# Redistribution of the per-rank expert-output sum over TensorE, ScalarE and VectorE in the kernel's tail, with new places for the diagonal weight matrices

A Trainium2 kernel in raw Bass, reviewed for correctness before it was run.

## The reference

~~~python
import math
import jax, jax.numpy as jnp
from jax import lax
import numpy as np
D_MODEL = 1024
BATCH = 1
SEQ = 512
DEPTH = 1
DEC_BATCH = 1
DEC_SEQ = 64
PAST_LEN = 256
CHUNK = 64
Q_BLOCK = 128
A_QK_DIM = 64
A_V_DIM = 2 * A_QK_DIM
A_HEADS = D_MODEL // 256
A_WIDTH = A_HEADS * A_V_DIM
B_DIM = 64
B_HEADS = D_MODEL // 128
B_WIDTH = B_HEADS * B_DIM
MIX_WIDTH = A_WIDTH + B_WIDTH
IN_SPLITS = [A_WIDTH, 2 * A_WIDTH, 3 * A_WIDTH, 3 * A_WIDTH + B_WIDTH, 3 * A_WIDTH + 2 * B_WIDTH]
IN_COLS = 3 * A_WIDTH + 3 * B_WIDTH
N_EXPERTS = 64
TOP_K = 6
N_GROUPS = 8
TOPK_GROUPS = 4
EXPERTS_PER_GROUP = N_EXPERTS // N_GROUPS
D_EXPERT = D_MODEL // 4
D_SHARED = D_MODEL // 4
ROUTED_SCALE = 2.5
EPS = 1e-6
NEG_INF = -1e30
kernel_name = "hymba_diffattn_stickbreak_moe_adaln_stream_step"
def rms(x):
    xf = x.astype(jnp.float32)
    y = xf * lax.rsqrt(jnp.mean(xf * xf, axis=-1, keepdims=True) + EPS)
    return y.astype(x.dtype)
def lambda_init_of(layer):
    return 0.8 - 0.6 * math.exp(-0.3 * layer)
def alibi_slopes():
    return jnp.exp2(-8.0 * (jnp.arange(A_HEADS, dtype=jnp.float32) + 1.0) / A_HEADS)
def diff_attention(q, k, v, qpos, kpos, lam):
    s = jnp.einsum('bqhmd,bkhmd->bmhqk', q, k).astype(jnp.float32) * (A_QK_DIM ** -0.5)
    dist = jnp.abs(qpos[:, None] - kpos[None, :]).astype(jnp.float32)
    bias = -alibi_slopes()[:, None, None] * dist
    visible = (kpos[None, :] // CHUNK) <= (qpos[:, None] // CHUNK)
    s = jnp.where(visible, s + bias, NEG_INF)
    p = jax.nn.softmax(s, axis=-1)
    w = p[:, 0] - lam * p[:, 1]
    return jnp.einsum('bhqk,bkhd->bqhd', w.astype(v.dtype), v)
def stick_breaking(q, k, v, qpos, kpos):
    z = jnp.einsum('bqhd,bkhd->bhqk', q, k).astype(jnp.float32) * (B_DIM ** -0.5)
    before = kpos[None, :] < qpos[:, None]
    log_keep = jnp.where(before, jax.nn.log_sigmoid(-z), 0.0)
    rev = lax.cumsum(log_keep, axis=3, reverse=True)
    after = jnp.concatenate([rev[..., 1:], jnp.zeros_like(rev[..., :1])], axis=-1)
    a = jnp.where(before, jnp.exp(jax.nn.log_sigmoid(z) + after), 0.0)
    return jnp.einsum('bhqk,bkhd->bqhd', a.astype(v.dtype), v)
def sweep_queries(fn, q, qpos):
    b, t = q.shape[:2]
    if t % Q_BLOCK != 0 or t <= Q_BLOCK:
        return fn(q, qpos)
    nb = t // Q_BLOCK
    qb = jnp.moveaxis(q.reshape((b, nb, Q_BLOCK) + q.shape[2:]), 1, 0)
    pb = qpos.reshape(nb, Q_BLOCK)
    out = lax.map(lambda blk: fn(blk[0], blk[1]), (qb, pb))
    out = jnp.moveaxis(out, 0, 1)
    return out.reshape((b, t) + out.shape[3:])
def moe_ffn(h, p):
    t = h.shape[0]
    scores = jax.nn.sigmoid((h @ p['w_router']).astype(jnp.float32))
    sel = scores + p['b_router'].astype(jnp.float32)
    group_score = lax.top_k(sel.reshape(t, N_GROUPS, EXPERTS_PER_GROUP), 2)[0].sum(-1)
    _, gidx = lax.top_k(group_score, TOPK_GROUPS)
    gkeep = jnp.any(gidx[..., None] == jnp.arange(N_GROUPS), axis=-2)
    sel = jnp.where(jnp.repeat(gkeep, EXPERTS_PER_GROUP, axis=-1), sel, NEG_INF)
    _, eidx = lax.top_k(sel, TOP_K)
    wts = jnp.take_along_axis(scores, eidx, axis=-1)
    wts = wts / jnp.sum(wts, axis=-1, keepdims=True) * ROUTED_SCALE
    comb = jnp.sum((eidx[..., None] == jnp.arange(N_EXPERTS)) * wts[..., None], axis=-2)
    g = jnp.einsum('td,edf->tef', h, p['w_gate'])
    u = jnp.einsum('td,edf->tef', h, p['w_up'])
    a = jax.nn.silu(g) * u * comb[..., None].astype(h.dtype)
    routed = jnp.einsum('tef,efd->td', a, p['w_down'])
    shared = (jax.nn.silu(h @ p['w_sg']) * (h @ p['w_su'])) @ p['w_sd']
    return routed + shared
def trunk_layer(x, c, past, layer, p):
    b, t, _ = x.shape
    mod = jax.nn.silu(c) @ p['w_ada'] + p['b_ada']
    sh1, sc1, g1, sh2, sc2, g2 = jnp.split(mod, 6, axis=-1)
    h = rms(x) * (1 + sc1[:, None]) + sh1[:, None]
    proj = h @ p['w_in']
    qa, ka, va, qb, kb, vb = jnp.split(proj, IN_SPLITS, axis=-1)
    ka = ka.reshape(b, t, A_HEADS, 2 * A_QK_DIM)
    va = va.reshape(b, t, A_HEADS, A_V_DIM)
    kb = kb.reshape(b, t, B_HEADS, B_DIM)
    vb = vb.reshape(b, t, B_HEADS, B_DIM)
    new_rows = (ka, va, kb, vb)
    if past is None:
        pos0 = 0
        ka_all, va_all, kb_all, vb_all = ka, va, kb, vb
    else:
        pk_a, pv_a, pk_b, pv_b = past
        pos0 = pk_a.shape[1]
        ka_all = jnp.concatenate([pk_a, ka], axis=1)
        va_all = jnp.concatenate([pv_a, va], axis=1)
        kb_all = jnp.concatenate([pk_b, kb], axis=1)
        vb_all = jnp.concatenate([pv_b, vb], axis=1)
    qpos = pos0 + jnp.arange(t, dtype=jnp.int32)
    kpos = jnp.arange(pos0 + t, dtype=jnp.int32)
    lam_init = lambda_init_of(layer)
    lp = p['lam'].astype(jnp.float32)
    lam = jnp.exp(jnp.sum(lp[0] * lp[1])) - jnp.exp(jnp.sum(lp[2] * lp[3])) + lam_init
    qa5 = qa.reshape(b, t, A_HEADS, 2, A_QK_DIM)
    ka5 = ka_all.reshape(b, pos0 + t, A_HEADS, 2, A_QK_DIM)
    oa = sweep_queries(lambda qq, pp: diff_attention(qq, ka5, va_all, pp, kpos, lam), qa5, qpos)
    oa = rms(oa) * p['g_sub_a'] * (1.0 - lam_init)
    qb4 = qb.reshape(b, t, B_HEADS, B_DIM)
    ob = sweep_queries(lambda qq, pp: stick_breaking(qq, kb_all, vb_all, pp, kpos), qb4, qpos)
    ob = rms(ob) * p['g_sub_b']
    o = jnp.concatenate([oa.reshape(b, t, A_WIDTH), ob.reshape(b, t, B_WIDTH)], axis=-1) @ p['w_out']
    x = x + g1[:, None] * o
    h2 = rms(x) * (1 + sc2[:, None]) + sh2[:, None]
    x = x + g2[:, None] * lax.map(lambda hs: moe_ffn(hs, p), h2)
    return x, new_rows
def setup_inputs(seed: int = 0) -> dict:
    key = jax.random.key(seed)
    ks = jax.random.split(key, 26)
    f32 = jnp.float32
    nrm = lambda k, shape, s: jax.random.normal(k, shape, f32) * s
    d = D_MODEL
    return {
        'x_prompt': nrm(ks[0], (BATCH, SEQ, d), 1.0),
        'x_sample': nrm(ks[1], (DEC_BATCH, DEC_SEQ, d), 1.0),
        'cache_a_k': nrm(ks[2], (DEPTH, DEC_BATCH, PAST_LEN, A_HEADS, 2 * A_QK_DIM), 1.0),
        'cache_a_v': nrm(ks[3], (DEPTH, DEC_BATCH, PAST_LEN, A_HEADS, A_V_DIM), 1.0),
        'cache_b_k': nrm(ks[4], (DEPTH, DEC_BATCH, PAST_LEN, B_HEADS, B_DIM), 1.0),
        'cache_b_v': nrm(ks[5], (DEPTH, DEC_BATCH, PAST_LEN, B_HEADS, B_DIM), 1.0),
        'c_prompt': nrm(ks[6], (BATCH, d), 1.0),
        'c_sample': nrm(ks[7], (DEC_BATCH, d), 1.0),
        'w_ada': nrm(ks[8], (DEPTH, d, 6 * d), 0.5 * d ** -0.5),
        'b_ada': nrm(ks[9], (DEPTH, 6 * d), 0.02),
        'w_in': nrm(ks[10], (DEPTH, d, IN_COLS), d ** -0.5),
        'lam_params': nrm(ks[11], (DEPTH, 4, A_QK_DIM), 0.1),
        'g_sub_a': 1.0 + nrm(ks[12], (DEPTH, A_V_DIM), 0.02),
        'g_sub_b': 1.0 + nrm(ks[13], (DEPTH, B_DIM), 0.02),
        'w_out': nrm(ks[14], (DEPTH, MIX_WIDTH, d), MIX_WIDTH ** -0.5),
        'w_router': nrm(ks[15], (DEPTH, d, N_EXPERTS), d ** -0.5),
        'b_router': nrm(ks[16], (DEPTH, N_EXPERTS), 0.01),
        'w_gate': nrm(ks[17], (DEPTH, N_EXPERTS, d, D_EXPERT), d ** -0.5),
        'w_up': nrm(ks[18], (DEPTH, N_EXPERTS, d, D_EXPERT), d ** -0.5),
        'w_down': nrm(ks[19], (DEPTH, N_EXPERTS, D_EXPERT, d), D_EXPERT ** -0.5),
        'w_shared_gate': nrm(ks[20], (DEPTH, d, D_SHARED), d ** -0.5),
        'w_shared_up': nrm(ks[21], (DEPTH, d, D_SHARED), d ** -0.5),
        'w_shared_down': nrm(ks[22], (DEPTH, D_SHARED, d), D_SHARED ** -0.5),
        'g_final': 1.0 + nrm(ks[23], (d,), 0.02),
    }
def reference(x_prompt, x_sample, cache_a_k, cache_a_v, cache_b_k, cache_b_v, c_prompt, c_sample,
              w_ada, b_ada, w_in, lam_params, g_sub_a, g_sub_b, w_out, w_router, b_router,
              w_gate, w_up, w_down, w_shared_gate, w_shared_up, w_shared_down, g_final):
    xp, xs = x_prompt, x_sample
    rows_p, rows_s = [], []
    for l in range(DEPTH):
        p = {'w_ada': w_ada[l], 'b_ada': b_ada[l], 'w_in': w_in[l], 'lam': lam_params[l],
             'g_sub_a': g_sub_a[l], 'g_sub_b': g_sub_b[l], 'w_out': w_out[l],
             'w_router': w_router[l], 'b_router': b_router[l], 'w_gate': w_gate[l],
             'w_up': w_up[l], 'w_down': w_down[l], 'w_sg': w_shared_gate[l],
             'w_su': w_shared_up[l], 'w_sd': w_shared_down[l]}
        xp, rp = trunk_layer(xp, c_prompt, None, l, p)
        xs, rs = trunk_layer(xs, c_sample, (cache_a_k[l], cache_a_v[l], cache_b_k[l], cache_b_v[l]), l, p)
        rows_p.append(rp)
        rows_s.append(rs)
    y_prompt = rms(xp) * g_final
    y_sample = rms(xs) * g_final
    new_a_k_p = jnp.stack([r[0] for r in rows_p])
    new_a_v_p = jnp.stack([r[1] for r in rows_p])
    new_b_k_p = jnp.stack([r[2] for r in rows_p])
    new_b_v_p = jnp.stack([r[3] for r in rows_p])
    new_a_k_s = jnp.stack([r[0] for r in rows_s])
    new_a_v_s = jnp.stack([r[1] for r in rows_s])
    new_b_k_s = jnp.stack([r[2] for r in rows_s])
    new_b_v_s = jnp.stack([r[3] for r in rows_s])
    return (y_prompt, y_sample, new_a_k_p, new_a_v_p, new_b_k_p, new_b_v_p, new_a_k_s, new_a_v_s, new_b_k_s, new_b_v_s)
_drawn_inputs = setup_inputs
def setup_inputs(seed=0):
    import zlib
    import numpy as np
    out = dict(_drawn_inputs(seed))
    spreads = {}
    factors = {'cache_b_k': 3.176, 'g_sub_a': 4.39, 'g_sub_b': 3.524, 'g_final': 2.908}
    for name, (base, spread) in spreads.items():
        noise = np.random.default_rng([zlib.crc32(name.encode()), seed]).standard_normal(out[name].shape)
        drawn = base * np.exp(spread * noise) if base else spread * noise
        out[name] = __import__('jax').numpy.asarray(drawn.astype(out[name].dtype))
    for name, factor in factors.items():
        out[name] = (out[name] * factor).astype(out[name].dtype)
    return out
~~~

## The kernel before

This version passed the check below.

Parts that the change does not touch are left out, as marked.

~~~python
from contextlib import ExitStack
import concourse.bass as bass
from concourse import mybir
F32 = mybir.dt.float32
I32 = mybir.dt.int32
U32 = mybir.dt.uint32
ALU = mybir.AluOpType
ACT = mybir.ActivationFunctionType
AX = mybir.AxisListType.X
P = 128
D = 1024
KC = D // P
TP, TS = 512, 64
T = TP + TS
TH = T // 2
NT = TP // P + 1
ROWS = [P, P, P, P, TS]
PAST = 256
PT = PAST // P
HA, HB = 4, 8
DB = 64
NE, NG, EG = 64, 8, 8
TOPK, TOPG = 6, 4
FE = 256
EPS = 1e-6
BIG = 1e30
LAM0 = 0.8 - 0.6
ADA_FIRST = 4
SLOT = 64
NI = NE + T * TOPK // SLOT
IC = NI + 4
YK = 8
ON_PE = [(5, 4, 3, 2), (5, 4, 3, 2), (5, 4, 3), (5, 4, 3)]
NONE = 1 << 14
def build(nc, x_prompt, x_sample, cache_a_k, cache_a_v, cache_b_k, cache_b_v, c_prompt, c_sample, w_ada, b_ada,
          w_in, lam_params, g_sub_a, g_sub_b, w_out, w_router, b_router, w_gate, w_up, w_down, w_sg, w_su, w_sd,
          g_final, y_prompt, y_sample, ak_p, av_p, bk_p, bv_p, ak_s, av_s, bk_s, bv_s):
    ctx = ExitStack()
    with ctx:
        sem = lambda name: ctx.enter_context(nc.semaphore(name))
        N_ARENA = 53000
        arena = ctx.enter_context(nc.sbuf_tensor("arena", [P, N_ARENA], F32))
        bank = [ctx.enter_context(nc.psum_tensor(f"bank{i}", [P, 512], F32)) for i in range(8)]
        top = [0]
        def take(n):
            top[0] += n
            assert top[0] <= N_ARENA, top[0]
            return top[0] - n
        def at(base, *shape, dt=F32):
            n = 1
# ... lines 51 to 57 left out
            elif len(shape) == 3:
                v = v.rearrange("p (a b c) -> p a b c", b=shape[1], c=shape[2])
            return v
        G_OUT = 6 + 12 - ADA_FIRST
        a_x = take(NT * D)
# ... lines 63 to 66 left out
        X = at(a_x, NT, D)
        HT = at(a_h, KC, T)
        OA = at(a_h, NT, D)
        RING = [at(a_ring + 4096 * i, KC, 512) for i in range(3)]
        QT = at(a_att, KC, T)
        OT = QT
        a_kt = a_att + KC * T
        KT = at(a_kt, KC, T)
        a_ckt = a_kt + KC * T
        CKT = at(a_ckt, KC, PAST)
        a_v = a_ckt + KC * PAST
        V = at(a_v, NT, D)
        XN = V
        TC = [at(a_v + 4 * TH * i, 4, TH) for i in range(4)]
        SB = [at(a_ckt, 4, 256), at(a_ckt + 1024, 4, 256), at(a_v + NT * D, 4, 256)]
        UB = [at(a_tmp + 3584 + TH * c, TH) for c in range(2)]
        WB = [at(a_tmp + 3584 + TH * (2 + c), TH) for c in range(2)]
        QK = [(QT, 0, -DB ** -0.5), (KT, 0, 1.0), (QT, 4, DB ** -0.5), (KT, 4, 1.0)]
        CV = at(a_v + NT * D, PT, D)
        BIAS = at(a_tmp, HA, 512)
        KO = [at(a_tmp + o, 512) for o in (2048, 2560, 3072, 5632, 6144, 6656)]
        CK = at(a_tmp + 3584, PT, D)
        a_keep = take(1536)
        SE = [at(a_tmp + 3584, 2, 512), at(a_tmp + 4608, 2, 512), at(a_keep, 2, 512)]
        JUNK = SE[2].rearrange("p a b -> p (a b)")
        WT = at(a_tmp + 5632, 2, 512)
        LK = at(a_tmp, 2, 1536)
        LS = [at(a_tmp + 6144 + 384 * i, 3, P) for i in range(2)]
        AT = at(a_tmp + 3072, 2, 1536)
        H2S = at(a_tmp, NT, D)
        SA = at(a_keep, 2, T)
        r_free = (G_OUT + 2) % 3
        r_late = [i for i in range(3) if i != r_free]
        NS = 5
        DN = [at(a_att + 4096 + 2048 * i, 2, D) for i in (3, 0, 1, 2)] + [at(a_tmp + 5120, 2, D)]
        gu_base = [a_ring + 4096 * r_late[0], a_att, a_ring + 4096 * r_late[1], a_ring + 4096 * r_free, a_h]
        GUE = [at(b, 2, KC, FE) for b in gu_base]
        GE = [w[:, 0, :, :] for w in GUE]
        UE = [w[:, 1, :, :] for w in GUE]
        WSG = RING[r_free]
        HG = [at(a_tmp + 512 * i, 512) for i in range(2)]
        YO = [at(a_tmp + 1024 + 512 * i, 512) for i in range(2)]
        HGT = at(a_tmp + 2048, 4, 2, SLOT)
        HGS = at(a_tmp + 2560, 512)
        SI = at(a_tmp + 4224, P)
        AC = at(a_tmp + 4352, P)
        AE = at(a_tmp + 4480, 2, SLOT)
        G1 = at(a_tmp + 5120, 2, D)
        G2 = [at(a_h + 4096, D), at(a_tmp + 3200, D)]
        GF = at(a_tmp + 1024, D)
        IDENT = at(take(P), P)
        NTRI = at(take(P), P)
        NONES = at(take(P), P)
        UP = at(take(P), P)
        ONES = at(take(P), P)
        SMT = at(take(66), 66)
        ADA_LATER = 12 - ADA_FIRST
        CTS = at(take(KC * (30 + 2 * ADA_LATER)), KC, 30 + 2 * ADA_LATER)
        CT = CTS[:, :, 2 * ADA_LATER - 2:]
        MR = at(take(512), 512)
        SELQ = at(take(2 * ADA_LATER), 2 * ADA_LATER)
        FIRST = 512 * ADA_FIRST
        ADA_AT = [a_att + FIRST * i for i in range(5)] + [a_v + NT * D, a_tmp + FIRST, a_tmp + 2 * FIRST]
        ADA = [at(b, FIRST) for b in ADA_AT]
        MOD = at(take(96), 48, 2)
        WR = at(take(KC * NE), KC, NE)
        BR = at(take(NE), NE)
        SQ = at(a_keep + 1024, 512)
        GA = at(take(2), 2)
        SS = at(take(NT), NT)
        RS = at(take(NT), NT)
        HALF = at(take(60), NT, 12)
        SUMS = at(take(NT * HA * 2), NT, HA, 2)
        MINS = at(take(6), 3, 2)
        CO = at(take(3), 3, 1)
        OS = at(take(60), NT, 12)
        OR = at(take(60), NT, 12)
        LAM = at(take(2), 2)
        NLAM = at(take(1), 1)
        SMALL = at(take(P), P)
        IDX = at(take(2 * IC), 2, IC, dt=U32)
        ICUR = at(take(4), 4, dt=U32)
        START = at(take(NE + 2), NE + 2, dt=I32)
        W6 = at(take(NT * YK), NT, YK)
        LPX = at(a_keep + 1024, 256)
        LPM = at(a_keep + 1280, 128)
        r0 = [a_att + 4096 + 4 * 2048]
        def rt(*shape, dt=F32):
# ... lines 155 to 158 left out
            assert r0[0] <= a_tmp
            return at(r0[0] - n, *shape, dt=dt)
        SC = rt(NT, NE)
        SEL = rt(NT, NE)
        G8 = rt(NT * NG, 8)
        GS = rt(NT, 12)
        GTOP = rt(NT, 8)
        GREP = rt(NT, 8)
        GOUT = rt(NT, 12)
        KEEP = rt(NT, NG)
        NEGK = rt(NT, NG)
        SELX = rt(NT, NE + 2)
        ETOP = rt(NT, 8)
        EREP = rt(NT, 8)
        EOUT = rt(NT, NE + 2)
        M = rt(NT, NE)
        LT = at(a_tmp + 6144, 256)
        MS = at(a_tmp + 5120, NT + 1, NE)
        COMB = rt(NT, NE)
        DEN = rt(NT)
        RDEN = rt(NT)
        NB_I = rt(NE, dt=I32)
        NB_J = rt(NE, dt=I32)
        NB = rt(NE)
        ZE = rt(NE)
        INC = rt(NE)
        STF = rt(NE + 2)
        SBE = rt(NE)
        SL = rt(NT, NE)
        S8 = rt(NT, 8)
        SIDX = rt(NT, 8, dt=I32)
        COLI = rt(NT, 8, dt=I32)
        PLI = rt(NT, 8, dt=I32)
        COLF = rt(NT, 8)
        PLF = rt(NT, 8)
        RECI = rt(NT, 8, dt=I32)
        RECF = rt(NT, 8)
        ITEMS = rt(IC)
        PLACES = rt(SLOT)
        oh_base = r0[0]
        OHI = [rt(TOPK, IC) for _ in range(2)]
        OHP = [rt(TOPK, SLOT) for _ in range(2)]
        WSD = at(oh_base, 2, D)
        EJ = at(a_tmp + 4736, TOPK, NE)
        DIAG = [at(o, n, P) for o, n in ((a_tmp + 4608, 4), (a_tmp + 2048, 4), (a_tmp + 2560, 3), (a_tmp + 4608, 3))]
        WTS = at(a_tmp + 3200, 3, P)[0:TS]
        WTQ = at(a_keep + 1152, 3, TS)
        YQ = at(a_att + 4096, 3, 2 * D)[:, :, 0:D]
        US = at(a_tmp, D)[0:TS]
        FREED = {5: 4, 4: 0, 3: 1, 2: 2}
        YW = {k: at(gu_base[j], 4, D) for k, j in FREED.items()}
        YW[0] = at(gu_base[3], 4, D)
        def y_row(t, k):
            return DN[(0, 1, 2, 4)[t]][:, 1, :] if k == 1 else YW[k][:, t, :]
        h2_rows = nc.dram_tensor("h2_rows", (T, D), F32, kind="Internal").ap()
        y_rows = nc.dram_tensor("y_rows", (T * YK, D), F32, kind="Internal").ap()
        pe_mark, pool_mark = sem("pe_mark"), sem("pool_mark")
        small_ld, x_ld, lam_ld, router_ld, ck_ld, cv_ld, sh_ld = map(sem, ("small_ld", "x_ld", "lam_ld", "router_ld", "ck_ld", "cv_ld", "sh_ld"))
        ring_ld = [sem(f"ring_ld{i}") for i in range(3)]
        ada_ld = [sem(f"ada_ld{i}") for i in range(KC)]
        ht_act, ht_dve = sem("ht_act"), sem("ht_dve")
        in0_ld = [sem(f"in0_ld{i}") for i in range(KC // 2)]
        pool_c, pool_s, dve_s, act_s = map(sem, ("pool_c", "pool_s", "dve_s", "act_s"))
        small_t, smt_ready, c_ready = map(sem, ("small_t", "smt_ready", "c_ready"))
        lam_sum, lam_exp, lam_neg, lam_bc, nlam_ready = map(sem, ("lam_sum", "lam_exp", "lam_neg", "lam_bc", "nlam_ready"))
        ada_done, mr_ready, mod_mm, mod_ready = map(sem, ("ada_done", "mr_ready", "mod_mm", "mod_ready"))
        sq_done, ms_ready, rs_ready, xn_ready = map(sem, ("sq_done", "ms_ready", "rs_ready", "xn_ready"))
        tr_done, tr_dve, tr_act = map(sem, ("tr_done", "tr_dve", "tr_act"))
# ... lines 227 to 238 left out
        lt_done, lt_evac, logit_done, sc_ready, h2t_done, h2_evac = map(sem, ("lt_done", "lt_evac", "logit_done", "sc_ready", "h2t_done", "h2_evac"))
        sg_done, sg_silu, as_ready, sd_done = map(sem, ("sg_done", "sg_silu", "as_ready", "sd_done"))
        mask_ready, pos_done, start_ready, sidx_ready, rec_ready, ohi_ready, ohi_rest, ohp_ready, oh_done, idx_ready = map(
            sem, ("mask_ready", "pos_done", "start_ready", "sidx_ready", "rec_ready", "ohi_ready", "ohi_rest", "ohp_ready", "oh_done", "idx_ready"))
        g2_mm, g2_ready = sem("g2_mm"), sem("g2_ready")
        exp_ld = [sem(f"exp_ld{i}") for i in range(NS)]
        gathered = [sem(f"gathered{i}") for i in range(2)]
        scattered = [sem(f"scattered{i}") for i in range(2)]
        cur_tok, cur_row, hgt_done, hgt_ready, gu_done, silu_done, ac_ready, at_done, ae_ready, dn_done, yo_ready, \
            hg_staged = map(sem, ("cur_tok", "cur_row", "hgt_done", "hgt_ready", "gu_done", "silu_done", "ac_ready", "at_done",
                                  "ae_ready", "dn_done", "yo_ready", "hg_staged"))
        gf_ld, yb_first, w6_ready, acc_ready, y_ready, y_stored, fin_x, init_ready, sc_clear, diag_ready = map(
            sem, ("gf_ld", "yb_first", "w6_ready", "acc_ready", "y_ready", "y_stored", "fin_x",
                  "init_ready", "sc_clear", "diag_ready"))
        yb_ld = [sem(f"yb_ld{i}") for i in range(NT)]
        rank_ld = {k: ada_ld[k] for k in (5, 4, 3, 2)}
        rank_ld[1] = in0_ld[1]
        RANK_IN = {5: 32, 4: 32, 3: 32, 2: 32, 1: 80}
        wts_ready, wtq_done, wtq_ready = lam_sum, lam_exp, lam_neg
        LAM_BASE = 1
        sp_mark = nlam_ready
        block = ctx.enter_context(nc.Block())
        def kp(w):
            return w.rearrange("(k p) n -> p k n", p=P)
        ada_v, in_v, out_v = kp(w_ada[0]), kp(w_in[0]), kp(w_out[0])
        cols = lambda v, n: v[:, :, 512 * n:512 * n + 512]
        G_IN = 0
        SEQ = (0, 1, 3, 4, 2, 5)
        groups = [[(cols(in_v, n), 0, 512)] for n in SEQ]
        G_ADA = len(groups)
# ... lines 269 to 271 left out
        def ring_count(g):
            return sum(16 * len(groups[i]) for i in range(g % 3, g + 1, 3) if i)
        def used(g):
            if g < G_ADA:
                return (st_pe, 14 * (g - G_IN + 1)) if g - G_IN < 4 else (proj_done, 5 * (g - G_IN - 3))
            return ada_done, ADA_FIRST + g - G_ADA + 1
        KEYS = [P, 2 * P, 3 * P, 4 * P, PAST + TS]
        BOFF = [384, 256, 128, 0, 128]
        UNITS = [(i, h) for i in range(NT) for h in range(HA)]
        VB_STEPS = [3, 3, 2, 2, 2, 2, 1, 1, 2, 1, 1, 2, 1, 1, 1, 1, 1, 1, 1, 1, 1, 1, 0]
        VB_OUT = [2, 7, 13]
# ... lines 283 to 285 left out
        ZO = [0, 512, 896, 1152]
        ZW = [512, 384, 256, 128]
        ZS = [(0, 512), (512, 384), (896, 384)]
# ... lines 289 to 292 left out
        WOB = [(0, 1), (2, 3), (5, 6), (0, 1)]
        SGB = [(2, 3), (0, 1), (4, 5), (6, 7)]
        SDB = [(4, 5), (6, 7), (0, 1), (2, 3), (4, 4)]
        HALF_TURNS = 4
        def sd_out(t, n):
            return bank[SDB[t][n]][0:P, :] if t < 4 else bank[SDB[t][n]][n * TS:n * TS + TS, :]
        def b_stat(v, h):
            return v[:, 0:4, HA + h] if h < HB else v[0:TS, 4, HA:HA + HB]
        @block.sync
        def _(sp):
# ... lines 303 to 377 left out
            for k in (5, 4, 3, 2, 1):
# ... lines 379 to 385 left out
                if k > 1:
                    sp.dma_start(YW[k], y_ranks[0:TP, place(k), :].rearrange("(t p) d -> p t d", p=P)).then_inc(rank_ld[k], 16)
                else:
                    for t in range(4):
                        sp.dma_start(y_row(t, 1), y_ranks[t * P:t * P + P, 1, :]).then_inc(rank_ld[1], 16)
            pairs = sp.value_load(START[0:1, NE + 1:NE + 2], min_val=1, max_val=NI // 2)
            sp.wait_ge(scattered[0], (pairs + 2) * 16)
# ... lines 393 to 396 left out
            for t in range(NT):
                if t == 2:
                    sp.dma_start(GF, g_final.rearrange("(a n) -> a n", a=1).to_broadcast([P, D])).then_inc(gf_ld, 16)
                if t < 4:
                    sp.dma_start(y_row(t, 0), y_ranks[t * P:t * P + P, 0, :]).then_inc(yb_ld[t], 16)
                else:
                    sp.dma_start(YQ, y_rows[TP * YK:T * YK, :].rearrange("(q f) d -> q f d", f=4)[:, 0:3, :]).then_inc(yb_ld[t], 16)
            for t in range(NT):
                sp.wait_ge(y_ready, t + 1)
# ... lines 406 to 410 left out
        def _(pool):
# ... lines 412 to 432 left out
            for a, (kp_o, ks_o) in enumerate(((ak_p, ak_s), (bk_p, bk_s))):
                for t in range(NT):
                    u = NT * a + t
                    pool.wait_ge(kb_evac, u + 1)
                    dst = kp_o[0, 0, t * P:t * P + P] if t < 4 else ks_o[0, 0]
                    pool.dma_start(dst.rearrange("s h d -> s (h d)"), KO[u % 6][0:ROWS[t], :]).then_inc(ko_stored[u % 6], 16)
            pool.wait_ge(proj_act, 5)
            store_values(0, av_p, av_s)
# ... lines 441 to 511 left out
            def gather(i, x, column):
# ... lines 513 to 515 left out
                pool.indirect_dma_start(HG[x], None, h2_halves, bass.IndirectOffsetOnAxis(ap=ICUR[:, x:x + 1], axis=0),
                                        bounds_check=2 * T - 1, oob_is_err=False).then_inc(gathered[x], 16)
            def scatter(i, x):
                pool.tensor_copy(ICUR[:, 2 + x:3 + x], IDX[:, 1, bass.ds(i, 1)]).then_inc(cur_row, 1)
                pool.wait_ge(cur_row, i + 1)
                pool.sem_inc(pool_mark)
                pool.indirect_dma_start(y_halves, bass.IndirectOffsetOnAxis(ap=ICUR[:, 2 + x:3 + x], axis=0), YO[x], None,
                                        bounds_check=2 * T * YK - 1, oob_is_err=False).then_inc(scattered[x], 16)
            gather(0, 0, IDX[:, 0, 1:2])
            gather(1, 1, IDX[:, 0, 2:3])
            pool.wait_ge(yo_ready, 1)
            for x in range(2):
                pool.indirect_dma_start(y_halves, bass.IndirectOffsetOnAxis(ap=IDX[:, 1, 0:1], axis=0), YO[x], None,
                                        bounds_check=2 * T * YK - 1, oob_is_err=False).then_inc(scattered[x], 16)
            pool.wait_ge(hg_staged, 1)
            gather(2, 0, IDX[:, 0, 3:4])
# ... lines 532 to 554 left out
        def _(pe):
# ... lines 556 to 559 left out
            def turn_chunk(src, k):
                for t in range(4):
                    last = pe.transpose(bank[k % 4][:, t * P:t * P + P], src[:, t, k * P:k * P + P], IDENT)
                last.then_inc(tr_done, 1)
            def turn(src, r, half=None, sample=None, begun=0, only_prompt=False):
                for k in range(begun, KC):
                    if k == 4 and half:
# ... lines 567 to 570 left out
                if not only_prompt:
                    turn_sample(src, sample)
            def turn_sample(src, sample=None, odd_apart=False):
                if sample:
                    pe.wait_ge(*sample)
# ... lines 576 to 624 left out
            pe.wait_ge(small_ld, 96)
            pe.transpose(bank[7][:, 0:66], SMALL[0:66, :], IDENT[0:66, 0:66]).then_inc(small_t, 1)
            pe.wait_ge(c_ready, 1)
            for k in range(4):
# ... lines 629 to 973 left out
            def turn_out():
                pe.transpose(bank[2][:, 0:P], AC, IDENT).then_inc(at_done, 1)
            def item(i, j, before, ahead=None):
                pe.wait_ge(hgt_ready, i + 1)
# ... lines 978 to 987 left out
                down(before)
                return after
            pe.wait_ge(sg_silu, 2)
            pe.wait_ge(wts_ready, LAM_BASE + 1)
            for x in range(3):
                last = pe.transpose(bank[3][:, x * TS:x * TS + TS], WTS[:, x, :], IDENT[0:TS, 0:TS])
            last.then_inc(wtq_done, 1)
            pe.wait_ge(hg_staged, 1)
# ... lines 996 to 998 left out
            def experts(e, count, turns):
                lo = pe.value_load(START[0:1, bass.ds(e, 1)], min_val=0, max_val=NI - 1)
                hi = pe.value_load(START[0:1, bass.ds(e + 1, 1)], min_val=1, max_val=NI)
                for j in range(count):
# ... lines 1003 to 1008 left out
                    lo, hi = hi, after
            def shared_out(t):
                r = ROWS[t]
                for f, n in ((0, 0), (1, 0), (0, 1), (1, 1)) if t < 4 else ((0, 0), (0, 1), (1, 0), (1, 1)):
                    pe.matmul(sd_out(t, n), SA[:, f, t * P:t * P + r], WSD[:, f, 512 * n:512 * n + 512], start=(f == 0), stop=False)
            with pe.Fori(0, HALF_TURNS) as g:
                experts(g * NS, NS, g)
            pe.wait_ge(as_ready, 1)
            pe.wait_ge(sh_ld, 48)
            shared_out(0)
            shared_out(1)
            with pe.Fori(HALF_TURNS, NE // NS) as g:
                experts(g * NS, NS, g)
            experts(NE // NS * NS, NE % NS, NE // NS)
            items = pe.value_load(START[0:1, NE:NE + 1], min_val=1, max_val=NI)
            pe.wait_ge(ac_ready, items + 1)
            turn_out()
            pe.wait_ge(ae_ready, items + 1)
            pe.wait_ge(yo_ready, items + 1)
            down(3)
            pe.wait_ge(hgt_ready, items + 1)
            on_rows(40, 0, 0, 1).then_inc(g2_mm, 1)
            pe.wait_ge(yo_ready, items + 2)
            on_rows(40, 1, 2, 3).then_inc(g2_mm, 1)
            def routed_out(t):
                r = ROWS[t]
                pe.wait_ge(diag_ready, t + 1)
                for x, k in enumerate(ON_PE[t]):
                    pe.wait_ge(rank_ld[k], RANK_IN[k])
                    for n in range(2):
                        last = pe.matmul(sd_out(t, n), DIAG[t][0:r, x, 0:r], y_row(t, k)[:, 512 * n:512 * n + 512], start=False, stop=(k == ON_PE[t][-1]))
                last.then_inc(sd_done, 1)
            for t in range(4):
                if t in (2, 3):
                    pe.wait_ge(g2_ready, t - 1)
                    shared_out(t)
                routed_out(t)
            pe.wait_ge(acc_ready, 1)
            shared_out(4)
            pe.wait_ge(yb_ld[4], 16)
            for x in range(3):
                for n in range(2):
                    last = pe.matmul(sd_out(4, n), WTQ[:, x, :], YQ[:, x, 512 * n:512 * n + 512], start=False, stop=(x == 2))
            last.then_inc(sd_done, 1)
        @block.scalar
        def _(act):
            n = [0]
            def chain(ins):
                n[0] += 1
                ins.then_inc(act_s, 1)
                act.wait_ge(act_s, n[0])
            def squares(t, junk, done, before):
                r = ROWS[t]
                act.wait_ge(done, before)
                act.activation(junk[0:r, :], X[0:r, t, :], ACT.Square, accum_out=SS[0:r, t:t + 1]).then_inc(done, 1)
            def turned(r, dst, scale, shift, ks=range(1, KC, 2)):
                for k in ks:
                    act.wait_ge(tr_done, 9 * r + k + 1)
                    if scale:
                        ins = act.activation(dst[:, k, 0:TP], bank[k % 4][:, :], ACT.Identity, scale=scale(k), bias=shift(k) if shift else 0.0)
                    else:
                        ins = act.copy(dst[:, k, 0:TP], bank[k % 4][:, :])
# ... lines 1071 to 1083 left out
            for k in range(1, KC, 2):
                for s, c in ((0, slice(0, TP)), (1, slice(TP, T))):
                    ins = act.activation(HT[:, k, c], HT[:, k, c], ACT.Identity, scale=MOD[:, 8 + k, s:s + 1], bias=MOD[:, k, s:s + 1])
                ins.then_inc(ht_act, 1)
            def keys_out(q):
                act.wait_ge(kb_done, q + 1)
                b = bank[5 + q % 2]
                if q < 2 * NT:
                    if q >= 6:
                        act.wait_ge(ko_stored[q % 6], 16)
                    r = ROWS[q % NT]
                    act.copy(KO[q % 6][0:r, :], b[0:r, :]).then_inc(kb_evac, 1)
                else:
                    j, a = divmod(q - 2 * NT, 2)
                    act.copy(CKT[:, 4 * a:4 * a + 4, j * P:j * P + P], b.rearrange("p (m c) -> p m c", c=P)).then_inc(kb_evac, 1)
            for i, (dst, m, s) in enumerate(QK):
                for c in range(2):
                    if i:
                        act.wait_ge(st_dve, 12 * (i - 1) + 11 + c)
                    act.wait_ge(st_pe, 14 * i + 1 + c)
                    act.activation(UB[c], bank[c][:, 0:TH], ACT.Copy, scale=s).then_inc(st_act, 1)
                for c in range(2):
                    act.wait_ge(st_pe, 14 * i + 3 + c)
                    act.activation(dst[:, m + c, 0:TH], bank[c][:, 0:TH], ACT.Copy, scale=s).then_inc(st_act, 1)
            for t in range(NT):
                act.wait_ge(proj_done, t + 1)
# ... lines 1110 to 1120 left out
            def a_exp(u):
                i, h = UNITS[u]
                r = ROWS[i]
                for m in range(2):
                    act.wait_ge(sa_read, 2 * u + m + 1)
                    s = SE[u % 3][0:r, m, 0:KEYS[i]]
                    act.activation(s, s, ACT.Exp, scale=-1.0, bias=MINS[0:r, u % 3, m:m + 1], accum_out=SUMS[0:r, i, h, m:m + 1]).then_inc(ea_done, 1)
            def a_turned(u):
                i, h = UNITS[u]
# ... lines 1130 to 1162 left out
            def b_fade(h):
                for x, s in enumerate((2, 1, 0)):
                    r, o, w, b = b_part(h, s)
                    v = LK[0:r, h % 2, o:o + w]
                    act.wait_ge(abs_ready, 3 * h + x + 1)
                    act.activation(v, v, ACT.Exp, scale=-1.0).then_inc(fade_ready, 1)
            def b_log(h):
                for x, s in enumerate((2, 1, 0)):
# ... lines 1171 to 1220 left out
            for k in range(1, KC, 2):
                ins = act.activation(HT[:, k, TP:T], bank[7][:, k * TS:k * TS + TS], ACT.Identity, scale=MOD[:, 32 + k, 1:2], bias=MOD[:, 24 + k, 1:2])
            ins.then_inc(tr_act, 1)
            act.wait_ge(logit_done, 1)
# ... lines 1225 to 1228 left out
            for t in range(NT):
                r = ROWS[t]
                b = 0 if t % 2 == 0 else 6
                act.wait_ge(h2t_done, t + 1)
# ... lines 1233 to 1236 left out
                act.dma_start(h2_rows[t * P:t * P + r, :], H2S[0:r, t, :]).then_inc(h2_stored, 16)
            for m in range(2):
                act.wait_ge(sg_done, m + 1)
                for x in range(2):
                    ins = act.activation(SA[:, m, x * TH:x * TH + TH], bank[SGB[m][x]][:, 0:TH], ACT.Silu)
                ins.then_inc(sg_silu, 1)
            act.wait_ge(h2_stored, 16 * NT)
            act.activation(AC, IDENT, ACT.Copy, scale=0.0).then_inc(ac_ready, 1)
            act.wait_ge(start_ready, 1)
            pairs = act.value_load(START[0:1, NE + 1:NE + 2], min_val=1, max_val=NI // 2)
            def stage(i, x, count):
                act.wait_ge(gathered[x], count)
                act.copy(HGS, HG[x]).then_inc(hg_staged, 1)
            def diagonals(t):
                for x, k in enumerate(ON_PE[t]):
                    ins = act.activation(DIAG[t][:, x, :], IDENT, ACT.Copy, scale=W6[:, t, k:k + 1])
                ins.then_inc(diag_ready, 1)
            stage(0, 0, 16)
            act.wait_ge(w6_ready, 1)
            diagonals(0)
            for x in range(3):
                for g in range(2):
                    k = x + 3 * g
                    ins = act.activation(WTS[:, x, :].rearrange("p (q g) -> p g q", g=2)[:, g, :], IDENT[0:TS, 0:TS], ACT.Copy, scale=W6[0:TS, 4, k:k + 1])
            ins.then_inc(wts_ready, 1)
            act.wait_ge(wtq_done, LAM_BASE + 1)
            act.copy(WTQ.rearrange("p x s -> p (x s)"), bank[3][:, 0:3 * TS]).then_inc(wtq_ready, 1)
            act.wait_ge(hgt_done, 1)
            stage(1, 1, 16)
            with act.Fori(0, pairs) as g:
                act.activation(CT[:, 0, 2:3], CT[:, 0, 3:4], ACT.Silu)
                for x in range(2):
                    i = g * 2 + x
                    act.wait_ge(at_done, i + 1)
                    act.copy(AE.rearrange("p f s -> p (f s)"), bank[2][:, 0:P]).then_inc(ae_ready, 1)
                    act.wait_ge(gu_done, i + 1)
                    act.activation(SI, bank[0][:, 0:P], ACT.Silu).then_inc(silu_done, 1)
                    act.wait_ge(hgt_done, i + 2)
                    stage(i + 2, x, (g + 2) * 16)
            act.wait_ge(at_done, pairs * 2 + 1)
            act.copy(AE.rearrange("p f s -> p (f s)"), bank[2][:, 0:P]).then_inc(ae_ready, 1)
            act.wait_ge(hg_staged, pairs * 2 + 2)
            act.wait_ge(hgt_ready, pairs * 2 + 1)
            act.wait_ge(hgt_done, pairs * 2 + 1)
            act.wait_ge(gu_done, pairs * 2)
            def first_term(t, k):
                act.activation(y_row(t, k), y_row(t, k), ACT.Copy, scale=W6[:, t, k:k + 1]).then_inc(yb_first, 1)
            def gate_rows(s):
                act.wait_ge(g2_mm, s + 1)
                for n in range(2):
                    ins = act.copy(G2[s][:, 512 * n:512 * n + 512], bank[2 * s + n][:, :])
                ins.then_inc(g2_ready, 1)
            diagonals(1)
            gate_rows(0)
            gate_rows(1)
            act.wait_ge(rank_ld[2], RANK_IN[2])
            first_term(2, 2)
            first_term(3, 2)
            diagonals(2)
            act.wait_ge(rank_ld[1], RANK_IN[1])
            first_term(0, 1)
            first_term(1, 1)
            act.wait_ge(sd_done, 1)
            diagonals(3)
            for t in range(NT):
                act.wait_ge(fin_x, t + 1)
                squares(t, y_row(t, 0) if t < 4 else US, sq_done, 2 * NT + t)
        @block.vector
        def _(dve):
            n = [0]
            def chain(ins):
                n[0] += 1
                ins.then_inc(dve_s, 1)
                dve.wait_ge(dve_s, n[0])
            def mod_later():
                dve.wait_ge(mod_mm, 12)
                for a, b in ((ADA_FIRST, 8), (8, 10), (10, 12)):
                    ins = dve.scalar_tensor_tensor(out=MOD[:, 4 * a:4 * b, :], in0=bank[6][:, 8 * (a - ADA_FIRST):8 * (b - ADA_FIRST)].rearrange("p (c s) -> p c s", s=2),
                                                   scalar=float(a == 8), in1=SMT[:, 16 + 4 * a:16 + 4 * b].unsqueeze(2).to_broadcast([P, 4 * (b - a), 2]),
# ... lines 1316 to 1326 left out
            def norm(t):
                r = ROWS[t]
                dve.tensor_scalar(XN[0:r, t, :], X[0:r, t, :], RS[0:r, t:t + 1], None, ALU.mult).then_inc(xn_ready, 1)
            def turned(r, dst, scale, shift, ks=range(0, KC, 2)):
                for k in ks:
                    dve.wait_ge(tr_done, 9 * r + k + 1)
                    if shift:
                        dve.tensor_scalar(dst[:, k, 0:TP], bank[k % 4][:, :], scale(k, 0), shift(k, 0), ALU.mult, ALU.add).then_inc(tr_dve, 1)
                    elif scale:
                        dve.tensor_scalar(dst[:, k, 0:TP], bank[k % 4][:, :], scale(k, 0), None, ALU.mult).then_inc(tr_dve, 1)
                    else:
                        dve.tensor_copy(dst[:, k, 0:TP], bank[k % 4][:, :]).then_inc(tr_dve, 1)
                if r == 2 or KC - 2 not in ks:
                    return
                dve.wait_ge(tr_done, 9 * r + 9)
                if not scale:
                    dve.tensor_copy(dst[:, :, TP:T], bank[4][:, :].rearrange("p (k s) -> p k s", s=TS)).then_inc(tr_dve, 1)
                    return
                for k in range(KC):
                    b = bank[4][:, k * TS:k * TS + TS]
                    if shift:
                        ins = dve.tensor_scalar(dst[:, k, TP:T], b, scale(k, 1), shift(k, 1), ALU.mult, ALU.add)
                    else:
                        ins = dve.tensor_scalar(dst[:, k, TP:T], b, scale(k, 1), None, ALU.mult)
                ins.then_inc(tr_dve, 1)
            dve.memset(CTS, 0.0)
# ... lines 1353 to 1680 left out
            for t in range(NT):
                for k in range(TOPK):
                    ins = dve.scalar_tensor_tensor(out=EJ[:, k, :], in0=SL[:, t, :], scalar=S8[:, t, k:k + 1], in1=COMB[:, t, :],
                                                   op0=ALU.is_equal, op1=ALU.mult, accum_out=W6[:, t, k:k + 1])
                chain(ins)
            dve.sem_inc(w6_ready)
# ... lines 1687 to 1701 left out
            with dve.Fori(0, pairs) as g:
                for x in range(2):
                    i = g * 2 + x
                    dve.wait_ge(hgt_done, i + 2)
                    dve.tensor_copy(hgt, bank[1][:, :]).then_inc(hgt_ready, 1)
                    dve.wait_ge(silu_done, i + 1)
                    dve.wait_ge(at_done, i + 1)
                    dve.tensor_tensor(AC, SI, bank[0][:, P:2 * P], ALU.mult).then_inc(ac_ready, 1)
                    out_rows(i, x, (g + 1) * 16)
            out_rows(pairs * 2, 0, (pairs + 1) * 16)
            def finish(t):
                r = ROWS[t]
                dve.wait_ge(rs_ready, 2 + NT + t)
                dve.scalar_tensor_tensor(out=X[0:r, t, :], in0=X[0:r, t, :], scalar=RS[0:r, t:t + 1], in1=GF[0:r, :], op0=ALU.mult, op1=ALU.mult).then_inc(y_ready, 1)
            def add_rank(t, k):
                acc = y_row(t, 1 if t < 2 else 2)
                chain(dve.scalar_tensor_tensor(out=acc, in0=y_row(t, k), scalar=W6[:, t, k:k + 1], in1=acc, op0=ALU.mult, op1=ALU.add))
            def routed(t):
                acc = y_row(t, 1 if t < 2 else 2)
                if t < 2:
                    dve.wait_ge(yb_first, t + 3)
                dve.wait_ge(yb_ld[t], 16)
                add_rank(t, 0)
                dve.wait_ge(sd_done, t + 1)
                for n in range(2):
                    a = acc[:, 512 * n:512 * n + 512]
                    ins = dve.tensor_tensor(a, a, sd_out(t, n), ALU.add)
                ins.then_inc(acc_ready, 1)
                dve.wait_ge(acc_ready, t + 1)
                dve.wait_ge(g2_ready, 2)
                chain(dve.tensor_tensor(acc, acc, G2[0], ALU.mult))
                dve.tensor_tensor(X[:, t, :], X[:, t, :], acc, ALU.add).then_inc(fin_x, 1)
            def routed_sample():
                dve.wait_ge(sd_done, NT)
                for n in range(2):
                    s = slice(512 * n, 512 * n + 512)
                    ins = dve.tensor_tensor(US[:, s], sd_out(4, n), G2[1][0:TS, s], ALU.mult)
                chain(ins)
                dve.tensor_tensor(X[0:TS, 4, :], X[0:TS, 4, :], US, ALU.add).then_inc(fin_x, 1)
            dve.wait_ge(rank_ld[1], RANK_IN[1])
            for t in (2, 3):
                dve.wait_ge(yb_first, t - 1)
                add_rank(t, 1)
            routed(0)
            dve.wait_ge(gf_ld, 16)
            for t in range(1, 4):
                routed(t)
                finish(t - 1)
            routed_sample()
            finish(3)
            finish(4)
_INS = ["x_prompt", "x_sample", "cache_a_k", "cache_a_v", "cache_b_k", "cache_b_v", "c_prompt", "c_sample", "w_ada", "b_ada",
        "w_in", "lam_params", "g_sub_a", "g_sub_b", "w_out", "w_router", "b_router", "w_gate", "w_up", "w_down",
        "w_shared_gate", "w_shared_up", "w_shared_down", "g_final"]
_OUTS = [(1, TP, D), (1, TS, D), (1, 1, TP, HA, P), (1, 1, TP, HA, P), (1, 1, TP, HB, DB), (1, 1, TP, HB, DB),
         (1, 1, TS, HA, P), (1, 1, TS, HA, P), (1, 1, TS, HB, DB), (1, 1, TS, HB, DB)]
def kernel(**inputs):
    import numpy as np
    import concourse.bacc as bacc
    from concourse.bass_utils import run_bass_kernel_spmd
    nc = bacc.Bacc("TRN2", target_bir_lowering=False, num_devices=1)
    arrays, args = {}, []
    for name in _INS:
        a = np.ascontiguousarray(inputs[name])
        arrays[f"in_{name}"] = a
        args.append(nc.dram_tensor(f"in_{name}", a.shape, F32, kind="ExternalInput").ap())
    for i, shape in enumerate(_OUTS):
        args.append(nc.dram_tensor(f"out_{i}", shape, F32, kind="ExternalOutput").ap())
    build(nc, *args)
    r = run_bass_kernel_spmd(nc, [arrays], core_ids=[0])
    return tuple(r.results[0][f"out_{i}"] for i in range(len(_OUTS)))
~~~

## The change

The tail sums six weighted expert rows per prompt token on top of the shared expert. The early-loaded ranks now go to the elementwise engines: ScalarE scales rank 5 in place, and VectorE adds ranks 4 and 3 (only rank 4 for tile 3). TensorE adds the late ranks 2, 1 and 0 through diagonal matrices, plus rank 3 for tile 3; VectorE keeps rank 0 of tile 0. All the diagonals get separate memory, so ScalarE need not wait for TensorE to finish tile 0, and the shared-expert products of tiles 2 and 3 move ahead of the rank matmuls.

~~~diff
--- before.py
+++ after.py
@@ -29,9 +29,9 @@
 SLOT = 64
 NI = NE + T * TOPK // SLOT
 IC = NI + 4
 YK = 8
-ON_PE = [(5, 4, 3, 2), (5, 4, 3, 2), (5, 4, 3), (5, 4, 3)]
+ON_PE = [(2, 1), (2, 1, 0), (2, 1, 0), (3, 2, 1, 0)]
 NONE = 1 << 14
 def build(nc, x_prompt, x_sample, cache_a_k, cache_a_v, cache_b_k, cache_b_v, c_prompt, c_sample, w_ada, b_ada,
           w_in, lam_params, g_sub_a, g_sub_b, w_out, w_router, b_router, w_gate, w_up, w_down, w_sg, w_su, w_sd,
           g_final, y_prompt, y_sample, ak_p, av_p, bk_p, bv_p, ak_s, av_s, bk_s, bv_s):
@@ -199,16 +199,20 @@
         OHI = [rt(TOPK, IC) for _ in range(2)]
         OHP = [rt(TOPK, SLOT) for _ in range(2)]
         WSD = at(oh_base, 2, D)
         EJ = at(a_tmp + 4736, TOPK, NE)
-        DIAG = [at(o, n, P) for o, n in ((a_tmp + 4608, 4), (a_tmp + 2048, 4), (a_tmp + 2560, 3), (a_tmp + 4608, 3))]
+        DIAG = [at(o, n, P) for o, n in ((a_tmp + 4864, 2), (a_tmp + 2048, 3), (a_tmp + 2432, 3), (a_tmp + 2816, 3))]
+        LATE = at(a_tmp + 4608, P)
         WTS = at(a_tmp + 3200, 3, P)[0:TS]
         WTQ = at(a_keep + 1152, 3, TS)
         YQ = at(a_att + 4096, 3, 2 * D)[:, :, 0:D]
         US = at(a_tmp, D)[0:TS]
         FREED = {5: 4, 4: 0, 3: 1, 2: 2}
         YW = {k: at(gu_base[j], 4, D) for k, j in FREED.items()}
         YW[0] = at(gu_base[3], 4, D)
+        def diag(t, k):
+            x = ON_PE[t].index(k)
+            return DIAG[t][:, x, :] if x < 3 else LATE
         def y_row(t, k):
             return DN[(0, 1, 2, 4)[t]][:, 1, :] if k == 1 else YW[k][:, t, :]
         h2_rows = nc.dram_tensor("h2_rows", (T, D), F32, kind="Internal").ap()
         y_rows = nc.dram_tensor("y_rows", (T * YK, D), F32, kind="Internal").ap()
@@ -1029,21 +1033,27 @@
             pe.wait_ge(hgt_ready, items + 1)
             on_rows(40, 0, 0, 1).then_inc(g2_mm, 1)
             pe.wait_ge(yo_ready, items + 2)
             on_rows(40, 1, 2, 3).then_inc(g2_mm, 1)
-            def routed_out(t):
-                r = ROWS[t]
+            def rank_out(t, k):
                 pe.wait_ge(diag_ready, t + 1)
-                for x, k in enumerate(ON_PE[t]):
+                if k:
                     pe.wait_ge(rank_ld[k], RANK_IN[k])
-                    for n in range(2):
-                        last = pe.matmul(sd_out(t, n), DIAG[t][0:r, x, 0:r], y_row(t, k)[:, 512 * n:512 * n + 512], start=False, stop=(k == ON_PE[t][-1]))
-                last.then_inc(sd_done, 1)
+                else:
+                    pe.wait_ge(yb_ld[t], 16)
+                for n in range(2):
+                    last = pe.matmul(sd_out(t, n), diag(t, k), y_row(t, k)[:, 512 * n:512 * n + 512], start=False, stop=(k == ON_PE[t][-1]))
+                if k == ON_PE[t][-1]:
+                    last.then_inc(sd_done, 1)
+            for t in (2, 3):
+                pe.wait_ge(g2_ready, t - 1)
+                shared_out(t)
+            rank_out(3, 3)
             for t in range(4):
-                if t in (2, 3):
-                    pe.wait_ge(g2_ready, t - 1)
-                    shared_out(t)
-                routed_out(t)
+                rank_out(t, 2)
+            for t in range(4):
+                for k in ON_PE[t][-2:] if t else (1,):
+                    rank_out(t, k)
             pe.wait_ge(acc_ready, 1)
             shared_out(4)
             pe.wait_ge(yb_ld[4], 16)
             for x in range(3):
@@ -1248,9 +1258,9 @@
                 act.wait_ge(gathered[x], count)
                 act.copy(HGS, HG[x]).then_inc(hg_staged, 1)
             def diagonals(t):
                 for x, k in enumerate(ON_PE[t]):
-                    ins = act.activation(DIAG[t][:, x, :], IDENT, ACT.Copy, scale=W6[:, t, k:k + 1])
+                    ins = act.activation(diag(t, k), IDENT, ACT.Copy, scale=W6[:, t, k:k + 1])
                 ins.then_inc(diag_ready, 1)
             stage(0, 0, 16)
             act.wait_ge(w6_ready, 1)
             diagonals(0)
@@ -1278,27 +1288,24 @@
             act.wait_ge(hg_staged, pairs * 2 + 2)
             act.wait_ge(hgt_ready, pairs * 2 + 1)
             act.wait_ge(hgt_done, pairs * 2 + 1)
             act.wait_ge(gu_done, pairs * 2)
-            def first_term(t, k):
-                act.activation(y_row(t, k), y_row(t, k), ACT.Copy, scale=W6[:, t, k:k + 1]).then_inc(yb_first, 1)
+            def first_term(t):
+                act.activation(y_row(t, 5), y_row(t, 5), ACT.Copy, scale=W6[:, t, 5:6]).then_inc(yb_first, 1)
             def gate_rows(s):
                 act.wait_ge(g2_mm, s + 1)
                 for n in range(2):
                     ins = act.copy(G2[s][:, 512 * n:512 * n + 512], bank[2 * s + n][:, :])
                 ins.then_inc(g2_ready, 1)
-            diagonals(1)
             gate_rows(0)
+            act.wait_ge(rank_ld[5], RANK_IN[5])
+            first_term(0)
             gate_rows(1)
-            act.wait_ge(rank_ld[2], RANK_IN[2])
-            first_term(2, 2)
-            first_term(3, 2)
-            diagonals(2)
-            act.wait_ge(rank_ld[1], RANK_IN[1])
-            first_term(0, 1)
-            first_term(1, 1)
-            act.wait_ge(sd_done, 1)
-            diagonals(3)
+            first_term(1)
+            for t in range(1, 4):
+                diagonals(t)
+            first_term(2)
+            first_term(3)
             for t in range(NT):
                 act.wait_ge(fin_x, t + 1)
                 squares(t, y_row(t, 0) if t < 4 else US, sq_done, 2 * NT + t)
         @block.vector
@@ -1713,16 +1720,15 @@
                 r = ROWS[t]
                 dve.wait_ge(rs_ready, 2 + NT + t)
                 dve.scalar_tensor_tensor(out=X[0:r, t, :], in0=X[0:r, t, :], scalar=RS[0:r, t:t + 1], in1=GF[0:r, :], op0=ALU.mult, op1=ALU.mult).then_inc(y_ready, 1)
             def add_rank(t, k):
-                acc = y_row(t, 1 if t < 2 else 2)
+                acc = y_row(t, 5)
                 chain(dve.scalar_tensor_tensor(out=acc, in0=y_row(t, k), scalar=W6[:, t, k:k + 1], in1=acc, op0=ALU.mult, op1=ALU.add))
             def routed(t):
-                acc = y_row(t, 1 if t < 2 else 2)
-                if t < 2:
-                    dve.wait_ge(yb_first, t + 3)
-                dve.wait_ge(yb_ld[t], 16)
-                add_rank(t, 0)
+                acc = y_row(t, 5)
+                if t == 0:
+                    dve.wait_ge(yb_ld[0], 16)
+                    add_rank(0, 0)
                 dve.wait_ge(sd_done, t + 1)
                 for n in range(2):
                     a = acc[:, 512 * n:512 * n + 512]
                     ins = dve.tensor_tensor(a, a, sd_out(t, n), ALU.add)
@@ -1737,12 +1743,13 @@
                     s = slice(512 * n, 512 * n + 512)
                     ins = dve.tensor_tensor(US[:, s], sd_out(4, n), G2[1][0:TS, s], ALU.mult)
                 chain(ins)
                 dve.tensor_tensor(X[0:TS, 4, :], X[0:TS, 4, :], US, ALU.add).then_inc(fin_x, 1)
-            dve.wait_ge(rank_ld[1], RANK_IN[1])
-            for t in (2, 3):
-                dve.wait_ge(yb_first, t - 1)
-                add_rank(t, 1)
+            for t in range(4):
+                dve.wait_ge(yb_first, t + 1)
+                for k in (4, 3) if t < 3 else (4,):
+                    dve.wait_ge(rank_ld[k], RANK_IN[k])
+                    add_rank(t, k)
             routed(0)
             dve.wait_ge(gf_ld, 16)
             for t in range(1, 4):
                 routed(t)
~~~

## The check

The check is the build for the chip, then a run in the instruction-level simulator with its race detector on. The run must end, and the outputs must be finite and agree with the reference within bounds. The ways it can end:

A. it passes
B. a data race: two accesses to the same memory (SBUF, PSUM or DRAM) that nothing orders, a PSUM bank conflict among them
C. a semaphore race: a wait that different increments can meet, or an increment or clear that is not ordered with a wait and can change what the wait sees
D. deadlock or hang: instructions wait on each other for ever, whether the build finds the cycle, the simulator stops, or the run times out
E. NaN or inf turns up in an output or on the way
F. wrong values: finite, but they differ from the reference by more than the check allows
G. a read of memory that was never written or still holds another tile's data, or an access out of bounds
H. the build refuses the kernel: no space, an operand or instruction that the hardware rules do not allow, or a check of the builder such as low-precision accumulation
I. the chip stops the program with an error

## The review, before the run

**Coverage of ranks.**
- Tile 0: rank 5 on ACT, 4 and 3 on DVE, 2 and 1 on PE, 0 on DVE through `add_rank(0, 0)`.
- Tiles 1 and 2: 5 on ACT, 4 and 3 on DVE, `(2, 1, 0)` on PE.
- Tile 3: 5 on ACT, 4 on DVE, `(3, 2, 1, 0)` on PE.

Each rank is counted once. The PE order is `rank_out(3, 3)`, then rank 2 of every tile, then `ON_PE[t][-2:] if t else (1,)`. That visits every listed pair once.

**Diagonal memory (least trusted).** Offsets are from `a_tmp`.
- `DIAG[0]` is 4864..5120, `DIAG[1]` 2048..2432, `DIAG[2]` 2432..2816, `DIAG[3]` 2816..3200 and `LATE` 4608..4736. None overlap, so dropping `act.wait_ge(sd_done, 1)` is sound.
- `DIAG[0]` lies over `EJ` (4736..5120). `w6_ready` orders it after the last `EJ` write.
- `LATE` starts where `AE` ends (4480+128) and stops where `EJ` starts.
- `DIAG[1]` and `DIAG[2]` cover `HGT` (2048..2560); `DIAG[2]` and `DIAG[3]` cover `HGS` (2560..3072). ACT has already waited for `hg_staged`, `hgt_ready` at `pairs * 2 + 1`, `hgt_done` at `pairs * 2 + 1` and `gu_done` at `pairs * 2`.
- 3072..3200 is a gap. Its earlier owner `H2S` is closed by `act.wait_ge(h2_stored, 16 * NT)`. `G2[1]` begins at 3200.

A hidden local view in the gap is the only remaining doubt here.

**Accumulator `y_row(t, 5)`.** It lies in `a_h`..`a_h`+4096, and `G2[0]` starts at +4096. ACT waits for `rank_ld[5]` at 32 before scaling in place. DVE waits `yb_first, t + 1`; ACT's four increments come in tile order 0, 1, 2, 3. DVE waits for `rank_ld[4]` and `rank_ld[3]` before reading them. Each `add_rank` is chained through `dve_s`.

**Rank 0.** PE waits `yb_ld[t]` for tiles 1 to 3 and DVE waits `yb_ld[0]`. ACT later uses `y_row(t, 0)` as junk for `squares`. That write follows `fin_x`, which follows `sd_done`, which follows the last PE read. For tile 0 the DVE read is chained before it.

**`sd_done`.** Only the last entry of each tuple increments it: tile 0 at rank 1, tiles 1 to 3 at rank 0, in tile order, then the sample. Counts 1 to 5 match DVE's waits.

**PSUM.** Tiles use banks (4,5), (6,7), (0,1), (2,3). `shared_out(2)` and `shared_out(3)` now run earlier but keep `pe.wait_ge(g2_ready, t - 1)`. Banks 0/1 and 2/3 are therefore rewritten only after `gate_rows` has read them. ACT may read banks 2/3 while PE writes 0/1; the Trainium skill's PSUM page makes different banks safe. Each bank's start matmul is in `shared_out`, and no second start falls within its accumulation. Bank 4 is reused only after `acc_ready` reaches 1.

**Deadlock.** PE's first rank matmul needs `diag_ready` at 4. ACT reaches that after `g2_mm` 1, `rank_ld[5]` and `g2_mm` 2. PE raises both `g2_mm` counts before waiting on `g2_ready`. The second needs `yo_ready` at `items + 2`, which DVE's final `out_rows` gives before DVE waits on `yb_first`. The rank loads on SP are unchanged and are issued before the rank 0 loads. ACT no longer waits on rank matmuls at all until `fin_x`. No cycle is visible.

**Shapes and numerics.** `diag(t, k)` is 128×128 and every prompt tile has 128 rows. `index(k)` gives at most 3, and only tile 3 reaches `LATE`. All six ranks of a prompt row are written, so a diagonal product cannot spread NaN from an unused row. Only the fp32 summation order changes.

Chances: A 89%, B 4%, C 1%, D 2%, E 0.5%, F 2%, G 1%, H 0.5%, I 0%.
Forecast: A.

## The result

The version passed the check. It also gave the right result on a Trainium2 chip.

## Which parts matter

Each of these was run through the same check:

- the change without its part at lines 1717 to 1744 (from `acc = y_row(t, 1 if t < 2 else 2)`) of the kernel before: failed with a data race ("RaceCondition: Single-core race (core 0) / WRITE(arena) without proper synchronization with prior op READ(arena) which is PE instruction #3589, but this WRITE is only synchronized with PE instructions through #3566. / Prior Instruction I-4427 :  PE Matmult wait:S[ada_ld2]>=32 out=[dt.float32@bank0_set:[[512, 128], [1, 512]]] in=[dt.float32@arena_set+20480:[[53000, 128], [1, 512]], dt.float32@arena_set+43392:[[53000, 128], [1, 128]]] start_tensor_calc=False stop_tensor_calc=False tile_size=(128, 128) tile_position=(0, 0) ")

## Why

**The accumulator and what TensorE reads.** This is the place the runs decide. TensorE now reads ranks 2, 1 and 0 (not rank 0 for tile 0), plus rank 3 for tile 3. Without a wait for those reads, the partial sums of the other engines need a row that TensorE does not read. `acc = y_row(t, 5)` is such a row, because 5 appears in no tuple of the new `ON_PE`.

With the VectorE part left out, the old `acc = y_row(t, 1 if t < 2 else 2)` stays, and the run fails with a data race. The printed read waits for `S[ada_ld2]>=32`, which is `rank_ld[2]`. It writes bank 0, and `SDB` gives banks (0, 1) to tile 2, so the matmul is `rank_out(2, 2)` with n = 0.

The addresses agree. `a_tmp` + 2432 is the first slot of `DIAG[2]`, which puts `a_tmp` at 40960 for the printed 43392. The layout puts `y_row(2, 2)` at 20480 if the left-out `take` sizes are the ones the views imply.

The message does not name the writer. The old first accumulation, `add_rank(2, 1)`, writes exactly that row after `yb_first` reaches 1. Nothing orders that write after the matmul, so it is the writer by inference.

**Order on the accumulator.** ScalarE scales rank 5 after `act.wait_ge(rank_ld[5], RANK_IN[5])`. The four `first_term` calls come in tile order, and VectorE waits `yb_first, t + 1`. It then waits for `rank_ld[4]` and, for tiles 0 to 2, `rank_ld[3]`, and each `add_rank` is chained.

**Diagonals and deadlock.** The diagonals are now disjoint: 2048..2432, 2432..2816, 2816..3200, 4608..4736 and 4864..5120 past `a_tmp`. The old layout reused 4608 for tile 3 and needed `act.wait_ge(sd_done, 1)` before `diagonals(3)`.

Had that wait stayed, it would have closed a cycle (not run). On TensorE, `rank_out(3, 3)` stands before `rank_out(0, 1)`. It waits for `diag_ready` at 4, which ScalarE gives in `diagonals(3)`. ScalarE would first wait for `sd_done` at 1, which comes from the later `rank_out(0, 1)`.

**PSUM.** Tiles 2 and 3 write banks 0/1 and 2/3, which also hold the gate rows. `pe.wait_ge(g2_ready, t - 1)` keeps their `shared_out` behind ScalarE's copies. Both `g2_mm` increments precede these waits on TensorE, so moving `shared_out` earlier adds no cycle. Bank 4 serves tile 0 and then the sample, and `pe.wait_ge(acc_ready, 1)` separates the two.

**Counts and flags.** Both `stop` and `sd_done` hang on `k == ON_PE[t][-1]`. The last ranks are issued in tile order, so the counts 1 to 4 fit VectorE's `sd_done, t + 1`. The sample gives 5. For tile 0, the tuple (1, 2) would mark the rank 2 matmul as the last although the rank 1 matmul is issued later (not run).

**Rank 0 as scratch.** ScalarE's `squares` overwrites `y_row(t, 0)` only after `fin_x`. That follows `sd_done`, which in tiles 1 to 3 follows TensorE's last read of the row; in tile 0 the reader is VectorE, whose chained `add_rank(0, 0)` comes first.

**Not settled.** Only the VectorE part was left out in a run. The diagonal layout, the TensorE order and the ScalarE order were not left out singly. Lines that are left out, such as the body of `out_rows` and the waits before the rank loads, are covered by the results, not by reading. No timing is shown.

## On a chip

A simulator pass, even with the race detector on, is not a run on the chip, and the Trainium skill's page "PSUM — Partial Sum Buffer" says that on the chip two engines in one bank and quadrant at the same time raise an error and can give wrong data. Here the version also gave the right result on a Trainium2 chip. Nothing shown says how many runs or inputs that covers.

## The review in hindsight

The forecast of A was right. The steps that carried it were the coverage list, which shows each rank counted once and rank 5 absent from TensorE, and the accumulator paragraph with its `yb_first` and `rank_ld` waits. The `sd_done` count and the search for a cycle through `diag_ready` and `g2_mm` also hold.

One gap is in the accumulator paragraph, which is right but is a list of waits. It did not say why the accumulator had to move: TensorE now reads ranks 1 and 2, the rows where the old code summed. The run with the VectorE part left out failed on TensorE's read of such a row. Comparing the new `ON_PE` tuples with the old `acc = y_row(t, 1 if t < 2 else 2)` shows it without a run.

## What to carry to other kernels

When work moves between engines, list for every buffer which engine now reads it, and check whether an in-place accumulator of another engine lies in that list without a semaphore that orders the two. Check the assignment of terms and the choice of accumulator row together: here the new TensorE and ScalarE parts with the old VectorE part gave a data race. Where two engines may touch one PSUM bank, look for the semaphore between them, since the Trainium skill's PSUM page says the hardware does not arbitrate.
